# A change to a kernel

A Trainium2 kernel in Tile. Each change is traced through the code before it is run; then its result is given, and at the end why.

## The inputs

From the reference program:

~~~python
D_MODEL = 1024
BATCH = 1
SEQ = 512
DEPTH = 2
GRID_W = 64
CTX_LEN = 256
HEAD_DIM = 64
ROPE_BASE = 10000.0
EPS = 1e-6
NEG_INF = -1e30
Q_BLOCK = 128
MLA_HEADS = 8
MLA_NOPE = 64
MLA_ROPE = 32
MLA_V = 64
MLA_Q_RANK = 256
MLA_KV_RANK = 128
MLA_IN = MLA_Q_RANK + MLA_KV_RANK + MLA_ROPE
NA_HEADS = 8
NA_KR_MAX = 8
NA_KC = 16
NA_CB = 16
NA_KB = 2 * NA_KC
SWA_HEADS = 16
SWA_KV_HEADS = 2
SWA_WINDOW = 128
SWA_BLOCK = 128
D_FF = (-(-8 * D_MODEL // 3) + 255) // 256 * 256
EVEN_IN = MLA_IN + 3 * NA_HEADS * HEAD_DIM
EVEN_OUT = MLA_HEADS * MLA_V + NA_HEADS * HEAD_DIM
ODD_IN = (SWA_HEADS + 2 * SWA_KV_HEADS) * HEAD_DIM
ODD_OUT = SWA_HEADS * HEAD_DIM
N_EVEN = (DEPTH + 1) // 2
N_ODD = DEPTH // 2
kernel_name = 'hybrid_mla_natten_swa_dit'
_drawn_inputs = setup_inputs
def setup_inputs(seed: int = 0) -> dict:
    key = jax.random.key(seed)
    ks = jax.random.split(key, 20)
    nrm = jax.random.normal
    f32 = jnp.float32
    return {
        'x': nrm(ks[0], (BATCH, SEQ, D_MODEL), f32),
        'c': nrm(ks[1], (BATCH, D_MODEL), f32),
        'ctx': nrm(ks[2], (BATCH, CTX_LEN, D_MODEL), f32),
        'c_ctx': nrm(ks[3], (D_MODEL,), f32),
        'mod_w': nrm(ks[4], (DEPTH, D_MODEL, 6 * D_MODEL), f32) * (0.5 * D_MODEL ** -0.5),
        'mod_b': nrm(ks[5], (DEPTH, 6 * D_MODEL), f32) * 0.02,
        'even_w_in': nrm(ks[6], (N_EVEN, D_MODEL, EVEN_IN), f32) * D_MODEL ** -0.5,
        'mla_q_norm': 1.0 + 0.02 * nrm(ks[7], (N_EVEN, MLA_Q_RANK), f32),
        'mla_kv_norm': 1.0 + 0.02 * nrm(ks[8], (N_EVEN, MLA_KV_RANK), f32),
        'mla_w_q_up': nrm(ks[9], (N_EVEN, MLA_Q_RANK, MLA_HEADS * (MLA_NOPE + MLA_ROPE)), f32) * MLA_Q_RANK ** -0.5,
        'mla_w_uk': nrm(ks[10], (N_EVEN, MLA_HEADS, MLA_KV_RANK, MLA_NOPE), f32) * MLA_NOPE ** -0.5,
        'mla_w_uv': nrm(ks[11], (N_EVEN, MLA_HEADS, MLA_KV_RANK, MLA_V), f32) * MLA_KV_RANK ** -0.5,
        'na_rel_bias': 0.2 * nrm(ks[12], (N_EVEN, NA_HEADS, 2 * NA_KR_MAX - 1, 2 * NA_KC - 1), f32),
        'even_w_out': nrm(ks[13], (N_EVEN, EVEN_OUT, D_MODEL), f32) * EVEN_OUT ** -0.5,
        'odd_w_in': nrm(ks[14], (N_ODD, D_MODEL, ODD_IN), f32) * D_MODEL ** -0.5,
        'swa_sinks': nrm(ks[15], (N_ODD, SWA_HEADS), f32),
        'odd_w_out': nrm(ks[16], (N_ODD, ODD_OUT, D_MODEL), f32) * ODD_OUT ** -0.5,
        'ffn_w_gate_up': nrm(ks[17], (DEPTH, D_MODEL, 2 * D_FF), f32) * D_MODEL ** -0.5,
        'ffn_w_down': nrm(ks[18], (DEPTH, D_FF, D_MODEL), f32) * D_FF ** -0.5,
        'final_norm': 1.0 + 0.02 * nrm(ks[19], (D_MODEL,), f32),
    }
def setup_inputs(seed=0):
    import zlib
    import numpy as np
    out = dict(_drawn_inputs(seed))
    spreads = {}
    factors = {'mla_q_norm': 8.0,
     'mla_kv_norm': 8.0,
     'na_rel_bias': 8.0,
     'swa_sinks': 28.791,
     'final_norm': 8.108}
    for name, (base, spread) in spreads.items():
        noise = np.random.default_rng([zlib.crc32(name.encode()), seed]).standard_normal(out[name].shape)
        drawn = base * np.exp(spread * noise) if base else spread * noise
        out[name] = jnp.asarray(drawn.astype(out[name].dtype))
    for name, factor in factors.items():
        out[name] = (out[name] * factor).astype(out[name].dtype)
    return out
~~~

## The kernel

This version passes the check below. Parts that the changes do not touch are left out, as marked.

~~~python
from collections import deque
from contextlib import ExitStack, contextmanager
import numpy as np
import concourse.bass as bass
from concourse import mybir
from concourse._compat import with_exitstack
F32 = mybir.dt.float32
F32R = mybir.dt.float32r
AF = mybir.ActivationFunctionType
ALU = mybir.AluOpType
P = 128
D = 1024
KT = D // P
NL = 512
NX = 256
NT = NL + NX
GW = 64
NBLK = 4
EPS = 1e-6
BIG = -1e30
NFF = 22
DIRECT = (2, 3)
FIRST_STEPS = (5, 10), (6, 12)
CHUNKS = ((0, 4), (4, 4), (8, 4), (12, 4), (16, 4), (20, 2)), ((0, 3), (3, 3), (6, 4), (10, 4), (14, 4), (18, 4))
MLA_SCALE = 96.0 ** -0.5
LOWEST = -3.0e38
LATS = slice(0, NL)
CTXS = slice(NL, NT)
HT = NT // 2
TOK1, TOK2 = slice(0, HT), slice(HT, NT)
BUFS = dict(b=24, part=4, st=12, wr=3, wh=3, wl=3, p=8, ph=4, pl=4, sm=10, nb=2)
SIZES = dict(b=3072, st=3072, p=3072, nb=3072, wr=4096, wh=4096, wl=4096, ph=2048, pl=2048, sm=96)
PBUFS = dict(s=3, t=2, o=1, d=2)
LAG = 1
EV = "dr"
QF = 0
LQ, EACH = 50, 0
NR = "nb"
PE_MODS = ((0, 1), (0, 0), (0, 4), (0, 5))
# ... lines 40 to 46 stand in the diff
VP = 0
TURN1, MANY = (0,), 0
RK, RQ, RL, SQ = (2, 0), (0, 0), (0, 0), 1
PT = (("p", "p", "p", "wr"), ("p", "p", "p", "wr"), ("p",))
COPY = ("vva", "vvva", "vva")
L3 = 50
SCHED = dict(schedule_with_timeline_sim=True)
TURN = ("ttd", "ttd", "td")
LOWER = 150
LOE = {(0, 2, 0): None, (0, 2, 1): None, (0, 5, 0): None, (0, 5, 1): 1, (1, 2, 0): None, (1, 2, 1): None, (1, 5, 0): None, (1, 5, 1): None}
# ... lines 57 to 63 stand in the diff
HB = 8
NEAR = (((0, 0, 256), (256, NL, NX)), ((256, 128, 192), (448, 64, 64), (0, NL, NX)),
        ((256, 256, 192), (448, 192, 64), (0, NL, NX)), ((0, 256, 512),))
NEAR_TILES = ((0, 1, 4, 5), (4, 5, 1, 6), (4, 5, 2, 7), (2, 3, 4, 5))
def pieces(c):
    cut = [(slice(max(c.start, x.start), min(c.stop, x.stop)), v) for v, x in enumerate((LATS, CTXS))]
    return [(x, v) for x, v in cut if x.start < x.stop]
def span(n):
    return max(0, n - 1), min(NBLK, n + 2)
@with_exitstack
def hybrid_kernel(ctx: ExitStack, tc, I, out):
    nc = tc.nc
    sb = ctx.enter_context(tc.tile_pool(name="sb"))
    ps = ctx.enter_context(tc.tile_pool(name="ps", bufs=1, space=bass.MemoryType.PSUM))
    dr = ctx.enter_context(tc.tile_pool(name="dr", bufs=1, space=bass.MemoryType.DRAM))
    count = [0]
    def T(tag, shape, dt=F32):
        count[0] += 1
        if tag not in SIZES:
            return sb.tile(shape, dt, tag=tag, name=f"{tag}_{count[0]}", bufs=BUFS.get(tag, 1))
        n = int(np.prod(shape[1:]))
        t = sb.tile([P, SIZES[tag] // (2 if dt == mybir.dt.bfloat16 else 4)], dt, tag=tag, name=f"{tag}_{count[0]}",
                    bufs=BUFS[tag])[: shape[0], :n]
        if len(shape) == 3:
            t = t.rearrange("p (a b) -> p a b", a=shape[1])
        return t
    def B(dt=F32, tag="b"):
        return T(tag, [P, NT], dt)
    def PS(tag):
        count[0] += 1
        return ps.tile([P, 512], F32, tag=tag, name=f"ps{tag}_{count[0]}", bufs=PBUFS[tag])
    ring = [0]
    def PG():
        ring[0] += 1
        return PS("stsdtsd"[ring[0] % 7])
    V, S, G, PE = nc.vector, nc.scalar, nc.gpsimd, nc.tensor
    def dma(o, i, eng=None):
        return (eng or nc.sync).dma_start(f(o), f(i))
    def f(ap):
        return ap.bitcast(F32) if ap.dtype == F32R else ap
    silu, marks = [], {}
    def behind(ins, *before):
        for x in before:
            tc.add_manual_dep(ins.ins, x.ins.name, mybir.DependencyInfo(mybir.DependencyClass.NoSync,
                              mybir.DependencyReason.DATA), reason="products in one run")
        return ins
    def in_turn(*ins):
        for a, b in zip(ins, ins[1:]):
            behind(b, a)
    def const(name, shape, dt=F32, eng=None):
        t = T(name if dt is F32 else "nb", shape, F32)
        dma(t, I[name], eng)
        if dt is F32:
            return t
        r = T(name + "_r", shape, dt)
        marks["cast"] = behind(S.copy(r, t), *silu)
        return r
    cond_col, pick = T("cond_col", [P, KT, 32]), T("pick", [P, 2])
    dma(cond_col, I["cond_col"])
    cond = T("cond", [P, 2, D])
    X = [B() for _ in range(KT)]
    for k in range(KT):
        load = dma(X[k][:, LATS], I["xc"][k, :, LATS], (nc.sync, S)[k % 2])
    silu.append(behind(S.activation(cond_col, cond_col, AF.Silu), load))
    ident_r = const("ident", [P, P], F32R, G)
    ident_cast = marks["cast"]
    dma(pick, I["pick"], G)
    modb = const("modb", [P, 96], eng=G)
    def load_cond(v, load, use):
        behind(dma(cond[:, v, :], I["cond"][v].partition_broadcast(P)), load)
        behind(S.activation(cond[:, v, :], cond[:, v, :], AF.Silu), use)
    ident = f(ident_r)
    eps = T("eps", [P, 1])
    V.memset(eps, EPS)
    ones = T("ones", [P, P])
    V.memset(ones, 1.0)
    zeros = T("zeros", [P, 1])
# ... lines 141 to 154 stand in the diff
                        w = two[:, k // 2 - 2] if k > 3 else T("nb", [P, 512])
                    else:
                        w = T("st", [P, 512]) if comp == 1 else T(("ph", "pl")[k // 2 % 2], [P, 512])
                    (G if comp == 5 else nc.sync).dma_start(w, I["mod_wp"][PE_MODS.index((l, comp)), c, k // 2])
                g = slice(32 * (k % 4), 32 * (k % 4) + 32)
                PE.matmul(o[g, :NX], cond_col[:, k], w[:, NX * (k % 2) : NX * (k % 2) + NX], start=k < 4, stop=k > 3)
            t, d = T("p", [P, NX]), get()
            S.copy(t, o[:, :NX])
            for m in range(2):
                behind(PE.matmul(d[:, 2 * m : 2 * m + 2], t[:, m * P : (m + 1) * P], pick, start=True, stop=True), *picks)
            for v in range(2):
                r = MOD[l, comp, v][:, 2 * c : 2 * c + 2]
                at = l * 48 + comp * 8 + 2 * c
                V.scalar_tensor_tensor(r, d[:, :4].rearrange("p (m x) -> p m x", x=2)[:, :, v], one,
                                       modb[:, at : at + 2], op0=ALU.add, op1=ALU.add)
                for m in range(2):
                    MOD[l, comp, v, 2 * c + m] = r[:, m : m + 1]
            yield
    def mod_tile(l, comp, m, vecs):
        at, ts, one = l * 48 + comp * 8 + m, {}, float(comp in (1, 4))
        if late:
            w = late[0]()
            G.dma_start(w, I["mod_w"][at])
            for v in vecs:
                if (l, comp, v) not in MOD:
                    MOD[l, comp, v] = T(f"mod{l}{comp}{v}", [P, 8])
                    first[l, comp, v] = m
                V.tensor_tensor_reduce(out=T("p", [P, D], mybir.dt.bfloat16), in0=w, in1=cond[:, v, :], op0=ALU.mult, op1=ALU.add,
                                       scale=1.0, scalar=0.0, accum_out=MOD[l, comp, v][:, m : m + 1])
                if m == KT - 1:
                    a = first.get((l, comp, v), 0)
                    t = MOD[l, comp, v][:, a:]
                    V.scalar_tensor_tensor(t, t, one, modb[:, at + a - m : at + 1], op0=ALU.add, op1=ALU.add)
                    for k in range(a, KT):
                        MOD[l, comp, v, k] = MOD[l, comp, v][:, k : k + 1]
            yield
            return
        for v in vecs:
            if m == 0:
                MOD[l, comp, v] = T(f"mod{l}{comp}{v}", [P, 8])
            ts[v] = MOD[l, comp, v][:, m : m + 1]
            first[l, comp, v] = m + 1
        if dense[0]:
            rs, ws = [], []
            for i in range(2):
                w, c = T(("ph", "pl")[i], [P, 512]), slice(512 * i, 512 * i + 512)
                dma(w, I["mod_w"][at, :, c])
                if 0 in vecs:
                    junk = T("p", [P, 512], mybir.dt.bfloat16)
                    behind(V.tensor_tensor_reduce(out=junk, in0=w, in1=cond[:, 0, c], op0=ALU.mult, op1=ALU.add, scale=1.0,
                                                  scalar=ts[0] if i else 0.0, accum_out=ts[0]), *started)
                ws.append(w)
            if 0 in vecs:
                V.scalar_tensor_tensor(ts[0], ts[0], one, modb[:, at : at + 1], op0=ALU.add, op1=ALU.add)
                MOD[l, comp, 0, m] = ts[0]
                yield
            if 1 in vecs:
                tile[0] += 1
                by_dve = TURN1[tile[0] % len(TURN1)] if tile[0] < MANY else 0
                for i, w in enumerate(ws):
                    c = slice(512 * i, 512 * i + 512)
                    if by_dve:
                        V.tensor_tensor_reduce(out=T("p", [P, 512], mybir.dt.bfloat16), in0=w, in1=cond[:, 1, c], op0=ALU.mult,
                                               op1=ALU.add, scale=1.0, scalar=ts[1] if i else 0.0, accum_out=ts[1])
                        continue
                    rs.append(T("part", [P, 1]))
                    G.tensor_tensor(w, w, cond[:, 1, c], op=ALU.mult)
                    S.activation(w, w, AF.Identity, accum_out=rs[i])
                if rs:
                    V.tensor_tensor(ts[1], rs[0], rs[1], op=ALU.add)
                V.scalar_tensor_tensor(ts[1], ts[1], one, modb[:, at : at + 1], op0=ALU.add, op1=ALU.add)
                MOD[l, comp, 1, m] = ts[1]
                yield
            return
        w = T("wr", [P, D])
        dma(w, I["mod_w"][at])
        for v, t in ts.items():
            junk = T("pl", [P, D], mybir.dt.bfloat16)
            V.tensor_tensor_reduce(out=junk, in0=w, in1=cond[:, v, :], op0=ALU.mult, op1=ALU.add, scale=1.0, scalar=0.0,
                                   accum_out=t)
            V.scalar_tensor_tensor(t, t, one, modb[:, at : at + 1], op0=ALU.add, op1=ALU.add)
            MOD[l, comp, v, m] = t
            yield
    def component(l, comp):
        if (l, comp) in PE_MODS:
            yield from mods_pe(l, comp, PG if dense[0] else PQ)
            return
# ... lines 242 to 248 stand in the diff
        for comp in (2, 4, 3, 5):
            for m in range(KT):
                yield from mod_tile(1, comp, m, (0,))
    mods = all_mods()
    def bg(n=1):
        for _ in range(n):
            next(mods, None)
    def mod(*which):
        while which not in MOD:
            bg()
        return MOD[which]
    def load_w(src, kt, m, eng=None, tag=None, after=()):
        r = T("wr", [P, kt * m])
        dma(r, src)
        h, lo = (B(F32R, tag)[:, : kt * m] if tag else T(x, [P, kt * m], F32R) for x in ("wh", "wl"))
        behind(S.copy(h, r), *after[:1])
        behind((G if eng else V).tensor_tensor(lo, r, f(h), op=ALU.subtract), *after[1:])
        return tuple(x.rearrange("p (k m) -> p k m", k=kt) for x in (h, lo))
    def mm3(outs, w, mov, first=True, last=True):
        wh, wl = w
        n = len(mov)
        begin = None
        for o, c in outs:
            for k, (mh, ml) in enumerate(mov):
                ins = PE.matmul(o, wh[:, k], mh[:, c], start=first and k == 0, stop=False)
                begin = begin or ins
                PE.matmul(o, wh[:, k], ml[:, c], start=False, stop=False)
                PE.matmul(o, wl[:, k], mh[:, c], start=False, stop=last and k == n - 1)
        return begin
    def banks(cols, get, rows=P):
        return [(get()[:rows, : c.stop - c.start], c) for c in cols]
    def PQ():
        return PS("d")
    outs = [0, None]
    def PO():
        if PBUFS["o"] > 1:
            return PS("o")[:, :NX]
        outs[0] += 1
        return outs[1][:, HALVES[outs[0] % 2]]
    def split(src, eng=None, dst=None):
        p, n = src.shape
        h, lo = dst or (B(F32R), B(F32R))
        marks["cast"] = S.copy(h[:p, :n], src)
        marks["split"] = (eng or V).tensor_tensor(lo[:p, :n], src, f(h[:p, :n]), op=ALU.subtract)
        return h, lo
    def spread(o, col):
        return PE.transpose(o, col, ident)
    def square_sum(acc, src, c, tag="p", eng=None):
        n = c.stop - c.start
        t = B(tag=tag)
        marks["square"] = S.activation(t[:, :n], src[:, c], AF.Square)
        if acc is None:
            return t
        marks["add"] = (eng or V).tensor_tensor(acc[:, :n], acc[:, :n], t[:, :n], op=ALU.add)
        return acc
    def rstd(acc, nfeat, c, r, get=PQ, tag="p"):
        n, accs = c.stop - c.start, [x for x in acc if x is not None] if type(acc) is list else [acc]
        m, d = n // P, get()
        col = T("sm", [P, 6, 2]).rearrange("p a b -> p (a b)")[:, :m]
        for j, a in enumerate(accs):
            for i in range(m):
                x = PE.matmul(d[:, i : i + 1], a[:, i * P : (i + 1) * P], ones[:, :1], start=i + j == 0,
                              stop=j == len(accs) - 1, skip_group_check=True)
                marks["sum"] = behind(x, *([marks["sum"]] if i + j else []))
        marks["root"] = S.activation(col, d[:, :m], AF.Sqrt, bias=eps, scale=1.0 / nfeat)
        marks["diag"] = V.reciprocal(col, col)
        for i in range(0, n, 512):
            w = min(512, n - i)
            d = get() if r is not None else PS("o")
            for j in range(0, w, P):
                at = (i + j) // P
                marks["spread"] = spread(d[:, j : j + P], col[:, at : at + 1].to_broadcast([P, P]))
            if r is None:
                return d
            S.copy(r[:, c.start + i : c.start + i + w], d[:, :w])
    class Columns:
        def __init__(self, bank, start):
            self.bank, self.start = bank, start
        def __getitem__(self, at):
            return self.bank[:, at[1].start - self.start : at[1].stop - self.start]
    def rms(srcs, c, r, get=PQ, tag="p"):
# ... lines 330 to 332 left out
        rstd(acc, P * len(srcs), c, r, get, tag)
    def modulate(dst, src, k, r, l, comp, v, c, eng=None, after=()):
# ... lines 335 to 340 left out
    class Norm:
        def __init__(self, src, use, eng=None, order=range(KT), two=None):
            self.src, self.use, self.eng, self.acc, self.order, self.two, self.marks = src, use, eng, None, order, two, {}
        def add(self, k, c):
            if c is self.two:
                self.acc = self.acc if k else [None] * 4
                i = (k > 3) + (k > 5) + (k > 6)
                self.acc[i] = square_sum(self.acc[i], self.src[k], c, eng=(G, V)[min(i, 1)])
# ... lines 349 to 358 left out
    def modulated(src, l, comp, eng=None, two=None):
# ... lines 360 to 365 left out
    def rope(dst, src, tabs, swap, scale=1.0, tag="b", eng=None):
# ... lines 367 to 370 left out
        eng = eng or G
# ... lines 372 to 374 left out
    def finish_pair(po, dn, nq):
        rc = T("sm", [P, 6, 2])
        V.reciprocal(rc[:, :nq], dn[:, :nq])
        for q0, n in ((0, 4), (4, 2))[: 1 if nq == 4 else 2]:
            c, d, wide = slice(q0 * P, (q0 + n) * P), PS("t"), T("pl", [P, 512])
            S.copy(wide[:, : n * P].rearrange("p (q s x) -> p q s x", s=2, x=64),
                   rc[:, q0 : q0 + n].unsqueeze(3).to_broadcast([P, n, 2, 64]))
            for i in range(n):
                spread(d[:, i * P : (i + 1) * P], wide[:, i * P : (i + 1) * P])
# ... lines 384 to 400 left out
    def units_of(lanes):
        size = lambda unit: sum(len(qs) for _, _, qs in unit)
        full, rest = [[] for _ in lanes], []
        for i, (_, blocks, qs) in enumerate(lanes):
# ... lines 405 to 413 left out
            elif rest and size(rest[-1] + cur) <= 4:
# ... lines 415 to 450 left out
    def latent_lane(h, qs, blocks):
        sc = PS("s")
        for i, n in enumerate(qs):
            h.scores(sc[:, i * NX : (i + 1) * NX], n, CTXS)
        for i, n in enumerate(qs):
# ... lines 456 to 461 left out
            take(p, slice(w, w + NX), sc[:, i * NX : (i + 1) * NX], zeros.to_broadcast([P, NX]), h.start, h.mx(n))
            take(p, slice(0, w), s, h.bias(n), h.mx(n), h.mx(n))
            exps(p, slice(0, w + NX), h.mx(n), h.dn(n))
# ... lines 465 to 479 left out
    def context_lane(h, qs, blocks):
        sc, p = PS("s"), B(tag="p")
        for i, n in enumerate(qs):
            c = slice(i * NX, (i + 1) * NX)
            h.scores(sc[:, c], n, CTXS)
            take(p, c, sc[:, c], zeros.to_broadcast([P, NX]), -LOWEST, h.mx(n))
            exps(p, c, h.mx(n), h.dn(n))
            for j in range(2):
                blocks[n, 4 + j] = p[:, i * NX + j * P : i * NX + (j + 1) * P]
        yield True
    def job(lanes, use, then=None):
        all_blocks = [{} for _ in lanes]
        for (h, qs), blocks in zip(lanes, all_blocks):
            yield from (context_lane if qs[0] > 3 else latent_lane if h.reach else near_lane)(h, qs, blocks)
        yield False
        o = PO()
        yield from weighted(o, [(h.v, blocks, qs) for (h, qs), blocks in zip(lanes, all_blocks)])
        use(o)
        if then:
            beside(then)
    def pair_jobs(hs, po, ctx_q, then):
        for qs in (((4, 5),) if ctx_q else ()) + ((0, 1), (2, 3)):
            c = slice(qs[0] * P, qs[0] * P + NX)
# ... lines 503 to 527 left out
        while side_work and (gen is None or gen in side_work):
            step()
    rate, len_jobs = [(0, 0)], [1]
    def attend(jobs, lag=LAG):
        todo = deque()
        outs[1] = PS("o") if PBUFS["o"] == 1 else None
        for j in jobs:
# ... lines 535 to 540 left out
            for x in pattern:
# ... lines 542 to 544 left out
                elif x == "f":
                    front = front and next(j)
                elif back:
# ... lines 548 to 561 left out
    def put_q(ts, scale, hi=None, lo=None, after=()):
        def use(src, c):
            for side, t in enumerate(ts):
                r, x = slice(64 * side, 64 * side + 64), slice(64 - 64 * side, 128 - 64 * side)
                if scale is None:
                    behind((hi or S.copy)(t[r, c], src[r]), *after)
                    (lo or G).tensor_tensor(t[x, c], src[r], f(t[r, c]), op=ALU.subtract)
# ... lines 569 to 601 left out
    def project(src, use, cols=(LATS, CTXS), m=P, every=2, eng=None, w=None, get=PQ):
        w = w or load_w(src, KT, m, eng)
        for c in cols:
            o, _ = banks([c], get, m)[0]
# ... lines 606 to 612 left out
    def keys_of(v, side, mixed=None):
        def get(kt):
            t, i = (v, kt) if kt < 6 else (mixed, kt - 6)
            return t[:, i * P + 64 * side : i * P + 64 * side + 64]
        return get
# ... lines 618 to 643 left out
    def chunk(comp, c):
        o, ins = PM(), []
        for k in range(KT):
            if k % 2 == 0:
                w = T("st", [P, 512]) if comp == 1 else T(("ph", "pl")[k // 2 % 2], [P, 512])
                fetch(w, I["mod_wp"][PE_MODS.index((0, comp)), c, k // 2])
            g = slice(32 * (k % 4), 32 * (k % 4) + 32)
            ins.append(PE.matmul(o[g, :NX], cond_col[:, k], w[:, NX * (k % 2) : NX * (k % 2) + NX], start=k < 4, stop=k > 3))
        run(ins[0], ins[-1])
        return o
    def chunk_put(comp, c, o):
        t, d = T("p", [P, NX]), PM()
        marks["sums"] = S.copy(t, o[:, :NX])
# ... lines 657 to 665 left out
    def load_start(k):
        w = T("wr", [P, 512])
        load = fetch(w, I["w_start"][k])
        if k < 6:
            t = T(("wh", "wl")[k % 2], [P, 1024], F32R)
# ... lines 671 to 688 left out
    for comp in (0, 1):
# ... lines 690 to 705 left out
    for c in range(4):
# ... lines 707 to 732 left out
        if c == 1:
            for k in range(KT):
                fetch(X[k][:, CTXS], I["xc"][k, :, CTXS])
# ... lines 736 to 753 left out
    def beside(gen):
        side_work.append(gen)
        return gen
    def nb_tiles(h):
        ts = [T("nb", [P, NT]) for i in range(2)]
        for i in range(2):
            dma(ts[i], I["nb"][h, i])
# ... lines 761 to 769 left out
    def gain(tiles, g0, col):
        for c in (LATS, CTXS):
            d, n = PQ(), c.stop - c.start
# ... lines 773 to 778 left out
    def gained(groups):
        d, m = PQ(), NT // P
        n = m * len(groups)
        col = T("sm", [P, 6, 2]).rearrange("p a b -> p (a b)")[:, :n]
        for i, (tiles, _) in enumerate(groups):
            acc = None
            for t in tiles:
                s = B()
                if SQ:
                    G.tensor_tensor(s, t, t, op=ALU.mult)
# ... lines 789 to 795 left out
        for i, (tiles, _) in enumerate(groups):
# ... lines 797 to 800 left out
        for i, (tiles, g0) in enumerate(groups):
# ... lines 802 to 804 left out
    rope0 = T("rope0", [P, 2, NL])
    behind(dma(rope0, I["rope0"]), marks["start"])
# ... lines 807 to 809 left out
    def projections():
        for p in range(2):
            yield from project(I["w_in0"][p], put_q(sets[p][0], 0.125), get=PG)
            yield from project(I["w_in0"][p + 4], put_k(sets[p][1], KC[0]), get=PG)
        for x in AFTER:
            if x in "012":
                lat_raw[int(x)] = B()
                yield from project(I["w_in0"][8 + int(x)], put(lat_raw[int(x)]), get=PG)
            elif x == "k":
                kr.append(B())
                yield from project(I["w_kr"], put_rope(kr[0], rope0, SWAP8, 32, tag="p"), m=32, get=PG)
            else:
                raws.append(B(tag="p"))
                i = int(x) - 5
                yield from project(I["w_in0"][(2, 6, 3, 7)[i]], put(raws[i], scale=(0.125, 1.0)[i % 2]), get=PG)
    def split_pair(p):
        tag = ("b", "st")[p - 2]
        q, k = raws[2 * p - 4 : 2 * p - 2]
        how = S.copy, G.tensor_copy, V.tensor_copy
        sets.append((new_q(tag), new_k(tag)))
        put_q(sets[p][0], None, how[RQ[p - 2]], (G, V)[RL[p - 2]])(q, slice(0, NT))
        yield
        put_k(sets[p][1], KC[1], how[RK[p - 2]])(k, slice(0, NT))
        yield
# ... lines 834 to 838 left out
    def up(w, mov, use):
        for c in (LATS, CTXS):
            o = banks([c], PQ)
            mm3(o, w, mov)
            use(*o[0])
            yield
    VM, KR, QR, KA, QA, ready = [], [], [], [], ([], []), []
    kn, qn, wu = [], [], {}
    ROPE, NOPE, USED = (slice(64, 96), slice(32, 64)), (slice(0, 64), slice(64, 128)), (slice(0, 96), slice(0, 128))
    def latent_norms():
        groups = [(lat_raw[2:], 2), (lat_raw[:2], 0)]
        yield from gained(groups)
        wu["ckv"], wu["cq"] = groups
    def mla_prepare():
        wu["kv"] = load_w(I["w_ukv"], 2, 512, G)
        w = load_w(I["w_qr"], 2, 256, G)
        wu["qn"] = load_w(I["w_qn"], 2, 512, G)
        KR.extend(split(kr[0][:32, :NT], V))
        yield
        yield from pair_ups(0)
        for i in range(2):
            t = B()
            yield from up(cut(w, i * P, P), wu["cq"], put_rope(t, rope0, SWAP8, scale=MLA_SCALE, eng=V if "r" in EV and i == 0 else None))
            QR.append(split(t, V))
            if i == 0:
                ready.append(latent_operands(0))
    def pair_ups(p):
        kn.append(B())
        qn.append(B())
        wk = wu["kv"]
        yield from up(cut((wk[0][:, 0:1], wk[1][:, 0:1]), p * P, P), wu["ckv"], put(kn[p]))
        yield from up(cut(wu["qn"], p * P, P), wu["cq"], put(qn[p], scale=MLA_SCALE))
        if p % 2 == VP:
            yield from values(p - VP)
    def values(p):
        VM.extend(B() for _ in range(2))
        wk = wu["kv"]
        for t in range(0, 6, 2):
            o = PQ()
            for i in range(2):
                tok = slice((t + i) * P, (t + i + 1) * P)
                three(o[:, i * NX : (i + 1) * NX], [x[:, tok] for x in wu["ckv"][0]],
                      [x[:, 1, p * P : p * P + NX] for x in wk], True, True)
            for j in range(2):
                copy(VM[p + j][:, t * P : (t + 2) * P].rearrange("p (t c) -> p t c", c=P),
                     o.rearrange("p (t j c) -> p t j c", t=2, j=2)[:, :, j])
            yield
    def latent_operands(h):
        p, s = divmod(h, 2)
        r, u = NOPE[s], USED[s]
        rr = slice(32 * (h % 4), 32 * (h % 4) + 32)
        if p < 2:
            if p == 0:
                KA.append([T("st", [P, NT], F32R) for _ in range(2)])
            QA[s].append([T("st", [P, NT], F32R) for _ in range(2)])
            for t in [*(KA[s] if p == 0 else ()), *QA[s][p]] if s else ():
                (V if "z" in EV else G).memset(f(t[:32]), 0.0)
            if p == 0:
                for i in range(2):
                    V.tensor_copy(KA[s][i][ROPE[s]], KR[i][:32])
        (ka, kc), (qa, qb) = KA[s], QA[s][p % 2]
        for x, (hi, lo) in ((kn[p], (ka, kc)), (qn[p], (qa, qb))):
            S.copy(hi[r], x[r])
            (V if "l" in EV and p < 1 else G).tensor_tensor(lo[r], x[r], f(hi[r]), op=ALU.subtract)
        for t, x in zip((qa, qb), QR[h // 4]):
            if "d" in EV:
                dma(t[ROPE[s]], x[rr])
            else:
                G.dma_start(t[ROPE[s]], x[rr])
        def scores(o, q, keys):
            q = slice(q * P, (q + 1) * P)
            PE.matmul(o, qa[u, q], ka[u, keys], start=True, stop=False)
            PE.matmul(o, qb[u, q], ka[u, keys], start=False, stop=False)
            PE.matmul(o, qa[u, q], kc[u, keys], start=False, stop=True)
        return scores
    VX = []
    def mix():
        t = B()
        for i in range(2):
            VX.append(t[:, 2 * P * i : 2 * P * i + 2 * P])
# ... lines 919 to 930 stand in the diff
            po = B()
            sums, mins = T("sm", [P, 6, 2]), T("sm", [P, 6, 2])
            hs = []
            for s in range(2):
                t1, ks = sets[p]
                hs.append(Head(s, stacked_scores(t1[s], ks[s]), keys_of(VN[p], s, VX[p]), None, nb_tiles(2 * p + s), -LOWEST, sums, mins))
            yield from pair_jobs(hs, po, True, finish(po, sums, 6))
            while len(sets) < min(p + 2, 4):
                step()
            ON.append(po)
    i = 0
    for _ in projections():
        i += 1
        bg(int(i * DBG) - int(i * DBG - DBG))
    dense[0] = False
    attend(na_jobs())
    drain()
    def in_rows(src, dst=None):
        h, lo = dst or (B(F32R), B(F32R))
        half_blocks = lambda x: x[:, LATS].rearrange("p (n r c) -> p r n c", n=GW // HB, c=HB)
        rows = lambda x: x[:, LATS].rearrange("p (r n c) -> p r n c", n=GW // HB, c=HB)
        S.copy(rows(h), half_blocks(src))
        S.copy(h[:, CTXS], src[:, CTXS])
        V.tensor_tensor(rows(lo), half_blocks(src), rows(f(h)), op=ALU.subtract)
        V.tensor_tensor(lo[:, CTXS], src[:, CTXS], f(h[:, CTXS]), op=ALU.subtract)
        return h, lo
    OM, O = [], []
    def mla_jobs():
        phase[0], lower[0] = 1, LOWER
        rate[0] = STEPS[1], BG[0][4]
        ready.append(latent_operands(1))
        for h in range(8):
            p, s = divmod(h, 2)
            if s == 0:
                g = beside(pair_ups(p + 1)) if p < 3 else None
                po = B()
                sums, mins = T("sm", [P, 6, 2]), T("sm", [P, 6, 2])
            yield from head_jobs(Head(s, ready[h], keys_of(VM[p], s), lambda n: (0, 4), lambda n: zeros.to_broadcast([P, NL]),
                                      -LOWEST, sums, mins), po, finish(po, sums, 6) if s else None)
            if s == 0 and g:
                drain(g)
            if h < 6:
                ready.append(latent_operands(h + 2))
            if h == 6:
                O.extend(in_rows(o) for o in ON)
            if s == 1:
                OM.append(po)
    attend(mla_jobs())
    drain()
    dense[0] = True
    late.append(lambda: T("rope0", [P, D]))
    H = []
    for k in range(KT):
        t = B()
        dma(t, I["xn"][k])
        H.append(t)
    O += [in_rows(o, (B(F32R, "st"), B(F32R, "st"))) for o in OM]
    def add_residual(m, o, l, comp, v, c, dst=None, base=None):
        base = base or H[m]
        if c is TOK2:
            for x, v in pieces(c):
                ins = add_residual(m, o[:, x.start - HT : x.stop - HT], l, comp, v, x, dst, base)
            return ins
        g = mod(l, comp, v, m)
        return V.scalar_tensor_tensor((dst or base)[:, c], o, g, base[:, c], op0=ALU.mult, op1=ALU.add)
    def fetched(m, c, tag="p"):
        t = B(tag=tag)
        G.dma_start(t[:, c], home[m][:, c])
        return t
    ahead, soon = {}, []
    def kept_w(src, m):
        if 2 < m < 6:
            soon.append(load_w(I["w_in1"][(8, 9, 0)[m - 3]], KT, P))
        return ahead[m]
    def keep_groups(k0, kc):
        n = NT // (kc * P)
        for a in range(0, KT, n):
            z = min(a + n, KT)
            r, t = T("wr", [P, n * kc * P]), [T("nb", [P, NT], F32R) if a == 0 else B(F32R, "st") for _ in range(2)]
            c = slice(0, (z - a) * kc * P)
            dma(r[:, c].rearrange("p (m c) -> p m c", m=z - a),
                I["w_dn"][0, a:z, :, k0 * P : (k0 + kc) * P].rearrange("m p c -> p m c"))
# ... lines 1013 to 1015 left out
    def output(src, mov, l, comp, streams, norm, units, dst=None, keep=False, base=None, wait=0):
        rest, kept, done = iter(()), [], []
        for i, (c, v) in enumerate(streams):
# ... lines 1019 to 1022 left out
            for m in range(KT):
# ... lines 1024 to 1028 left out
                if i and norm.two:
                    behind(ins, *(own[x] for x in {2: ("sum",), 4: ("spread",)}.get(m, ())))
                    before = before + [own["diag"]] if m == 2 else before
                done.append(behind(add_residual(m, o[0][0], l, comp, v, c, dst and dst[m], base and base(m, c)), *before))
                if c is TOK1:
                    G.dma_start(home[m], H[m])
# ... lines 1035 to 1049 left out
    def combined(src, l, comp, c1, c2):
# ... lines 1051 to 1054 left out
        def unit(tag):
            if not room.get(tag):
# ... lines 1057 to 1059 left out
        def modulated_to(t, src, k, r, c, at, after=()):
# ... lines 1061 to 1110 left out
        return Norm(src, use, G if l else None, (0, 4, 1, 5, 2, 6, 3, 7)), ops, sums
    def parts(t, h, lo, after=()):
# ... lines 1113 to 1116 left out
    output(lambda m: I["w_out0"][m], O, 0, 2, ((TOK2, 0), (TOK1, 0)), norm, BG[2])
    def product(o, w, x, first=False):
        for k in range(4):
            wh, wl = (y[:, k * P : k * P + P] for y in w)
            xh, xl = x[k]
            PE.matmul(o, wh, xh, start=first and k == 0, stop=False, skip_group_check=not first)
            PE.matmul(o, wh, xl, start=False, stop=False, skip_group_check=not first)
            PE.matmul(o, wl, xh, start=False, stop=k == 3, skip_group_check=not first)
    class Pair:
        def __init__(self, l, j, ops, cs, tag, after=()):
# ... lines 1127 to 1129 left out
        def weights(self):
            h = [slice(0, 512), slice(512, 1024)]
            g, u = T("wr", [P, D]), T("wr", [P, D])
            dma(g, I["w_gu"][self.l, self.j, 0])
            dma(u, I["w_gu"][self.l, self.j, 1])
            two = lambda: (T("wh", [P, D], F32R), T("wl", [P, D], F32R))
# ... lines 1136 to 1138 left out
            s1, s2 = T("pl", [P, 512]), T("ph", [P, 512])
            behind(V.tensor_tensor(s1, u[:, h[0]], u[:, h[1]], op=ALU.add), *self.after)
            V.tensor_tensor(s2, s1, g[:, h[0]], op=ALU.subtract)
            self.s2 = parts(s2, *(x[:, h[0]] for x in w2))
# ... lines 1143 to 1147 left out
            V.tensor_tensor(s4, g[:, h[1]], s2, op=ALU.subtract)
# ... lines 1149 to 1159 left out
        def body(self):
            self.y = PG()[:, : self.w]
            product(self.z, self.s2, self.ops["T2"])
# ... lines 1163 to 1167 left out
        def tail(self):
# ... lines 1169 to 1172 left out
            for c in (self.c2, self.c1) if self.w > NX else (slice(0, 2 * self.w),):
                V.tensor_tensor(self.s[:, c], self.s[:, c], self.t[:, c], op=ALU.mult)
                parts(self.s[:, c], *(x[:, c] for x in self.dst))
    def first_pairs(l, ops, cs, tags, own):
        panels = [(j, i) for j in range(DIRECT[l]) for i in range(2)]
        tiles = [([B(F32R, tags[j]) for _ in range(2)], B(tag="p")) for j in range(DIRECT[l])]
        ws = {}
        def half(ns, second):
            for n in ns:
                if n not in ws:
                    ws[n] = load_w(I["w_gu"][l, panels[n][0], panels[n][1]], KT, P,
                                   after=(own["square"], own["add"]) if n == 2 else ())
            c, a, os = cs[second], (("11", "21"), ("12", "22"))[second], [PG()[:, : cs[0].stop] for _ in ns]
            for x, k in enumerate((0, 4, 1, 5, 2, 6, 3, 7)):
                for n, o in zip(ns, os):
                    after = when.pop(len(steps), ())
                    steps.append(behind(three(o, [y[:, k] for y in ws[n]], ops[a[k // 4]][k % 4], x == 0, x == 7)[0], *after))
# ... lines 1190 to 1208 left out
    def ffn(l, ops, sums, cs, tags, own, more, down, final):
        for ci, (k0, kc) in enumerate(CHUNKS[l]):
            hs, last = [], None
            ahead.clear()
            for j in range(k0, k0 + kc):
# ... lines 1214 to 1218 left out
                elif j >= DIRECT[l]:
# ... lines 1220 to 1229 left out
            src = lambda m: I["w_dn"][l, m, :, k0 * P : (k0 + kc) * P]
# ... lines 1231 to 1235 left out
            if ci < len(CHUNKS[l]) - 1:
                for m in range(KT):
                    down(m, lambda: ahead.get(m) or load_w(src(m), kc, P), hs)
# ... lines 1239 to 1241 left out
    norm1, A = modulated(new, 1, 0, G, LATS)
    def down0(m, w, hs):
# ... lines 1244 to 1248 left out
        G.dma_start(home[m], t)
# ... lines 1250 to 1261 left out
    dma(rope1, I["rope1"])
    mask = T("nb", [P, 384])
    dma(mask, I["swa_mask"])
# ... lines 1265 to 1268 left out
    def swa_queries(p, every=1, get=PQ):
        q, sets[p] = B(), new_q()
        yield from project(I["w_in1"][p], put_rope(q, rope1, SWAP16, scale=0.125), (LATS,), every=every, get=get)
# ... lines 1272 to 1283 left out
    for i in range(2):
        beside(project(None, kv_use[i], (CTXS,), w=kv[i], get=PG))
# ... lines 1286 to 1305 left out
    def swa_jobs():
        for p in range(8):
# ... lines 1308 to 1312 left out
            yield from pair_jobs(hs, po, False, swa_finish(p, po, sums, mins))
# ... lines 1314 to 1316 left out
    for p in range(1, 8):
        beside(swa_queries(p))
# ... lines 1319 to 1323 left out
    rate[0] = STEPS[2], 0
# ... lines 1325 to 1333 left out
    output(lambda m: I["w_out1"][m], O, 1, 2, ((HALVES[1], 0), (HALVES[0], 0)), norm, (0, 0), wait=1)
# ... lines 1335 to 1339 left out
    def final1(src, hs):
# ... lines 1341 to 1352 left out
        def factors(col):
            d = PS("o")[:, :NX]
# ... lines 1355 to 1362 left out
        def square(m, c, sq):
            t = B(tag="p")[:, :NX]
# ... lines 1365 to 1368 left out
            return [(G if m < 4 else V).tensor_tensor(sq[-1], sq[-1], t, op=ALU.add)][m < 4 :]
        for c in HALVES:
            sq, turn = [], []
            for m in range(KT):
                if c is HALVES[0]:
                    kept.append(ahead.get(m) or load_w(src(m), len(hs), P, None, "b"))
                elif m == 2:
                    last, col, ins = root(first, PQ())
                    turn.append(ins)
                elif m == 3:
                    d, last = factors(col)
                elif m > 4:
                    turn += outputs(d, HALVES[0], (2 * m - 10, 2 * m - 9), (nc.sync,))
                o = PG()[:, :NX]
# ... lines 1383 to 1393 left out
        _, col, ins = root(sq, PQ())
# ... lines 1395 to 1408 left out
def _arrange(a):
# ... lines 1410 to 1418 left out
    w = [a["mod_w"][l, :, c * D : c * D + D].reshape(4, 2, P, 4, NX).transpose(3, 0, 2, 1, 4) for l, c in PE_MODS]
    r["mod_wp"] = np.stack(w).reshape(-1, 4, 4, P, 512)
# ... lines 1421 to 1439 left out
    tiles = []
# ... lines 1441 to 1447 left out
    none = np.zeros((8, P, NX), np.float32)
    r["nb"] = np.stack([np.concatenate([tiles[a], none, tiles[b]], axis=2) for a, b in ((0, 1), (3, 2))], axis=1)
# ... lines 1450 to 1468 left out
def kernel(**inputs):
# ... lines 1470 to 1472 left out
    from concourse import mybir as _mybir
    from concourse.bass_utils import run_bass_kernel_spmd as _run
# ... lines 1475 to 1485 left out
~~~

## The check

Each version is built for the chip and then run in the instruction-level simulator with its race detector on. The run must end, and the outputs must be finite and agree with the reference within bounds. A version can fail by a data race, a semaphore race, a deadlock, NaN or inf, wrong values, a read of memory that it has not written, or a refusal by the build. The simulator fills memory that was never written with NaN and refuses most reads of bytes that still belong to an earlier tile. Tile gives a tile its slot at its first write; tiles of one tag take their slots in the order in which the code first writes them, while other ready work may be reordered; a deadlock over slots is found when the kernel is built.

## Change 1, to the kernel above

~~~diff
--- before.py
+++ after.py
@@ -40,7 +40,7 @@
 KEEP = 1
 OUTQ = 1
 E1, EF = 1, 1
-ORDER = ("2", "n3", "m", "")
+ORDER = ("s2", "n3", "m", "")
 AFTER = "012k5678"
 DBG = 0.38
 KC = (0, 1, 0)
@@ -57,7 +57,7 @@
 PATTERN = ("fbsfbsfbbsfs",) * 3
 BG = ((0, 0, 0, 0, 0), (2, 3), (0, 0), (0, 0))
 FIRST = 2000
-STEPS = ((2, 3, 4, 4), 5, 3)
+STEPS = ((6, 4, 4, 4), 5, 3)
 HALVES = (slice(0, 256), slice(256, 512))
 SWAP8 = [(i // 16) * 16 + (i % 16 + 8) % 16 for i in range(32)]
 SWAP16 = [(i + 16) % 32 for i in range(32)]
@@ -141,14 +141,20 @@
     G.memset(zeros, 0.0)
     MOD, picks, started = {}, [], []
     dense, tile, late, first = [True], [-9], [], {}
-    def mods_pe(l, comp, get):
+    def mods_pe(l, comp, get, wide=None):
         one = float(comp in (1, 4))
         for v in range(2):
             MOD[l, comp, v] = T(f"mod{l}{comp}{v}", [P, 8])
         for c in range(4):
             o = get()
             for k in range(KT):
-                if k % 2 == 0:
+                if k % 4 == 0 and wide:
+                    ws = T(wide[k // 4], [P, 1024])
+                    for i in range(2):
+                        G.dma_start(ws[:, 512 * i : 512 * i + 512], I["mod_wp"][PE_MODS.index((l, comp)), c, k // 2 + i])
+                if wide:
+                    w = ws[:, 512 * (k // 2 % 2) : 512 * (k // 2 % 2) + 512]
+                elif k % 2 == 0:
                     if comp == 5:
                         if k == 4:
                             two = T("rope0", [P, 2, 512])
@@ -242,7 +248,7 @@
         for m in range(KT):
             yield from mod_tile(l, comp, m, (0, 1))
     def all_mods():
-        for comp in (2, 4, 3, 5):
+        for comp in (2, 3, 5):
             yield from component(0, comp)
         for comp in (1, 0):
             yield from component(1, comp)
@@ -919,12 +925,14 @@
             v = VN[len(VX) - 1]
             for r, c in ((slice(0, 64), slice(2 * P, 4 * P)), (slice(64, 128), slice(0, 2 * P))):
                 G.tensor_copy(VX[-1][r], v[r, c])
+    def scales():
+        yield from mods_pe(0, 4, PQ, ("wh", "wl"))
     def na_jobs():
         for p in range(4):
             if p == 3:
                 lower[0] = L3
             for x in ORDER[p]:
-                beside(split_pair(int(x)) if x in "23" else {"n": latent_norms, "m": mla_prepare}[x]())
+                beside(split_pair(int(x)) if x in "23" else {"n": latent_norms, "m": mla_prepare, "s": scales}[x]())
             rate[0] = STEPS[0][p], BG[0][p]
             if p % 2 == 0:
                 mix()
~~~

### Trace

1. The diff, hunk by hunk.
 - `ORDER`: pair 0 gets side job "s" ahead of "2".
 - `STEPS[0]`: (2, 3, 4, 4) becomes (6, 4, 4, 4).
 - `mods_pe`: parameter `wide`. It makes one [P, 1024] tile per four k in the named tags, filled by two `G.dma_start` of 512 columns, and `w` is a slice.
 - `all_mods`: component (0, 4) leaves the background list.
 - `scales()` runs `mods_pe(0, 4, PQ, ("wh", "wl"))` from side work. PSUM tag d; SBUF tags wh, wl, p, mod040, mod041.

2. Indices of the wide loads. At k=0, `wide[0]`="wh" and i=0,1 load panels 0 and 1. At k=4, `wide[1]`="wl" and `k // 2 + i` gives 2 and 3. `r["mod_wp"]` is reshaped to (-1, 4, 4, P, 512), so panel 3 is the last. k=0,1 read `ws[:, 0:512]`; k=2,3 read 512:1024; k=4,5 read 0:512 of wl; k=6,7 read 512:1024. Inside, `NX * (k % 2)` picks the same 256 columns as before. Each byte read is written by one of the two loads. Values and bounds agree.

3. Do the sizes and dtypes fit? `SIZES` gives wh and wl 4096 bytes, which is 1024 fp32. T builds [P, 1024] F32 and slices `[:, :1024]`. The DMA has equal dtypes on both sides, so Pool issue involves no cast. The stationary operand `cond_col[:, k]` is F32 as before, and so is the moving operand. Space does not grow, since no tag or buffer is added.

4. Does the branch order leave `w` unset when `wide` is None? `if k % 4 == 0 and wide` is skipped, `if wide` is skipped, and `elif k % 2 == 0` sets w as before. At odd k, w stays. With `wide`, the old elif never fires. Closed by the `elif`.

5. PSUM. PQ is tag d with two banks. Per chunk, `o = get()` and `d = get()` take both. The sums read o through `S.copy(t, o[:, :NX])`, then matmuls write d from t, then V reads d. Nothing in a chunk holds either past the `yield`. Each of the row groups 0..31 to 96..127 of o gets a `start` at k<4 and an add at k>3; one group per quadrant, and the Trainium skill's PSUM page says a first matmul clears bits per bank and quadrant, so they stay apart. `pick`, `cond_col` and `modb` have tags of their own.

6. wh and wl have three slots each. The four chunks take four of each in sequence. Every reader is in the same chunk, and `mla_prepare`'s lasting kv and qn weights are queued two pairs later ("m" at p=2). Scales comes first in the list for pair 0. How `step()` picks a generator is left out, but the printed `while len(sets) < min(p + 2, 4): step()` after pair 1 needs sets[2], which split_pair(2) supplies.

7. Tag p has eight slots. `raws` hold four until the splits. `scales` adds one short tile per chunk, and split_pair(2) now falls at steps 5 and 6 of 6 instead of 1 and 2 of 2. The last one still ends with the first job's budget. How `attend` spreads them is left out, as is `near_lane`, so the peak cannot be formed here. This stays a small open risk.

8. Who writes MOD[0, 4, v, m] before it is read? Base: the background list. Now: `scales`, ended at latest by `drain()` after `attend(na_jobs())`. `mod()` loops on `bg()` while the key is missing, which would never end for (0, 4), but the first consumer visible is the ffn norm of layer 0 in `output`, after both drains. Closed.

9. The removed entry moves everything after it up by four background steps. Where does that put component (0, 5)? Its branch takes `two = T("rope0", [P, 2, 512])`. Tag rope0 is in neither BUFS nor SIZES, so it has one slot, and `rope0 = T("rope0", [P, 2, NL])` is loaded just before `projections()` and read last in `mla_prepare` by `put_rope(t, rope0, ...)`. So (0, 5) may not start during the projections.

10. Background steps per component in the dense phase: `mod_tile` with vecs (0, 1) yields twice for each of 8 m, so 16 for comp 2 and 16 for comp 3; `mods_pe` yields 4. Base: 16 + 4 + 16 = 36 before (0, 5) begins. After: 32.

11. Steps taken: `bg(int(i * DBG) - int(i * DBG - DBG))` sums to about int(0.38 * trips). `projections` runs 4 + 8 projects: two pairs of q and k, then "012k5678", hence 12. `project` has two column ranges and `every=2` over KT=8. The loop's yield line is left out; one yield per two k gives 4 per range, 8 per project, 96 in all. Then 0.38 * 96 = 36.48, hence 36 steps. Base: exactly comps 2, 4 and 3, with (0, 5) untouched. This fits the passing code. After: 32 steps finish comps 2 and 3, and steps 33 to 36 run all four chunks of (0, 5) while rope0 is live.

12. Following that case. Chunk 0 of (0, 5) writes nb tiles for k=0 and 2; at k=4 the `G.dma_start` into `two` needs the only rope0 slot. It frees after the rope reads in `mla_prepare`. The chunk's matmuls k=4..7 wait, so `S.copy(t, o[:, :NX])`, the first write of a p tile, waits. All later p tiles are first written behind it, including most attention probabilities. `o` also holds its PG bank, and the bank of `d` cannot be first written, so later banks of that tag wait too. The q rope in `mla_prepare` needs PQ banks and lies behind those. Thus rope0's release waits on work that waits for rope0: a cycle found when the kernel is built.

13. The reserve: if `project` yields less often (84 trips or fewer), the total is at most 32 in int terms (0.38 * 84 = 31.9), and (0, 5) stays out of the phase. `BG[0]` is all zeros, so the attention phases do not advance it either, and it would begin after `dense[0] = True`, when rope0 is free. The `first` bookkeeping also allows a component left half done, which fits smaller counts.

14. Weighing. The wide loads, their slots and the MOD hand-over close on printed lines. The only fault that leads to a failure is the early start of (0, 5) on the single rope0 slot. It rests on the natural count of 96 trips, which matches the base's 36 steps exactly, but the yield line itself is left out. The forecast is a slot deadlock at build, held with moderate confidence.

Verdict before the run: it deadlocks (chance of passing: 45 in 100).

### Result

The version deadlocked.

~~~text
DeadlockException: Deadlock detected!
Tile rope0_344_1663 (needed by I-1664, InstDMACopy from kernel.py::164) is waiting for a slot of tag 'rope0' of pool 'sb' (bufs=1); all of that tag's slots are held by rope0_173_688.
Tile st_474_2211 (needed by I-2217, InstTensorCopy from kernel.py::573) is waiting for a slot of tag 'st' of pool 'sb' (bufs=12); all of that tag's slots are held by st_161_652, st_162_653, st_163_654, st_164_655, st_165_656, st_166_657, st_167_658, st_168_659, st_169_660, st_170_661, st_171_662, st_172_663.
Tile nb_376_1821 (needed by I-1823, InstDMACopy from kernel.py::101) is waiting for a slot of tag 'nb' of pool 'sb' (bufs=2); all of that tag's slots are held by nb_366_1783, nb_367_1787.
Tile wh_402_1918 (needed by I-1919, InstDMACopy from kernel.py::154) is waiting for a slot of tag 'wh' of pool 'sb' (bufs=3); all of that tag's slots are held by wh_385_1842, wh_392_1874, wh_397_1896.
Tile wl_403_1925 (needed by I-1926, InstDMACopy from kernel.py::154) is waiting for a slot of tag 'wl' of pool 'sb' (bufs=3); all of that tag's slots are held by wl_386_1849, wl_393_1881, wl_398_1903.
If the tiles on a line above must be live at the same time, raise bufs= for their tag or give some of them another tag.
  line 1489, in kernel: with _tile.TileContext(nc, **SCHED) as tc:
~~~

## Trying a fix

Steps 9 to 12 found it: `rope0_173_688` is the live rope table and `rope0_344_1663`, line 164, is `two` of (0, 5); the st, nb, wh and wl waits follow. A repair can stop background work at the end of (0, 3); retuning `DBG` depends on an unprinted trip count.

~~~diff
--- before.py
+++ after.py
@@ -950,5 +950,6 @@
     for _ in projections():
         i += 1
-        bg(int(i * DBG) - int(i * DBG - DBG))
+        if (0, 3, 1, KT - 1) not in MOD:
+            bg(int(i * DBG) - int(i * DBG - DBG))
     dense[0] = False
     attend(na_jobs())
~~~

The key (0, 3, 1, 7) is stored just before step 32 yields, so no later trip can enter (0, 5), whatever the trip count. `BG[0]` stays zero until rope0 is free. `scales` then runs for real during pair 0, its four chunks sharing p with four held `raws`; wh and wl turn over per chunk. The slot order in the left-out `attend` and `near_lane` is the remaining risk, smaller than the evidence for this fault. Chance of passing: 77 in 100.

The patched version passed the check.

The pass confirms that holding background work at the end of (0, 3) removes the cycle, with `scales` still first for pair 0; it does not fix the trip count. The patched version was not run on a chip. The patch cures the fault and gives up background steps past 32 beside the projections. Another place is the `two` branch of `mods_pe`, with a tile of another tag. That the other waits follow is likely: it leans on left-out lines.

## Why change 1 failed

The rule that decides the case is the single slot of tag rope0: by the message, a slot is not handed on while its holder is still needed. Before the change only the step count protected the `two` branch: with (0, 4) in the list, 36 steps came before (0, 5).

On a chip. The build stops while the instructions are being ordered, so no program exists and nothing reaches a chip.

The trace in hindsight. The forecast was right. Steps 9, 10 and 12 decided it, with the grant of step 11 above 32. The result settles the doubt of step 13: (0, 5) did start while the rope table was live. Step 11 rested on a left-out yield line, and neither run settles its 96 trips, since the patched version stops at a key and not at a count. Step 12's chain through p and PSUM tiles is likely, since the message names neither tag. Step 7's doubt about tag p is settled for the check: the patched version keeps "s2" and the short p tiles of `scales`, and it passed.

To carry over. When an item leaves a background generator advanced at a fixed rate, recount the steps granted against those needed before the next item, and check whether that next item needs a slot of a tag whose slots are all held by tiles still read later, by work that may itself have to wait for the item.
